# A change to a kernel

A Trainium2 kernel in Tile. Each change is traced through the code before it is run; then its result is given, and at the end why.

## The inputs

From the reference program:

~~~python
D_MODEL = 1024
BATCH = 1
SEQ = 1024
DEPTH = 2
N_MIXERS = 2
N_A = (DEPTH + 1) // 2
N_B = DEPTH // 2
N_META = 16
EXPAND = 2
E_CONV = EXPAND * D_MODEL
CONV_WIDTH = 3
E_MLSTM = EXPAND * D_MODEL
N_HEADS = 4
DV = E_MLSTM // N_HEADS
DK = DV // 2
QK = N_HEADS * DK
CHUNK = 64
RMS_EPS = 1e-6
kernel_name = "hybrid_shortconv_mlstm_interleaved"
_drawn_inputs = setup_inputs
def setup_inputs(seed: int = 0) -> dict:
    key = jax.random.key(seed)
    ks = jax.random.split(key, 12)
    f32 = jnp.float32
    x = jax.random.normal(ks[0], (BATCH, SEQ, D_MODEL), f32)
    meta_tokens = jax.random.normal(ks[1], (N_META, D_MODEL), f32)
    norm_w = 1.0 + 0.05 * jax.random.normal(ks[2], (DEPTH, D_MODEL), f32)
    conv_in_w = jax.random.normal(ks[3], (N_A, D_MODEL, 4 * E_CONV), f32) * D_MODEL ** -0.5
    conv_w = jax.random.normal(ks[4], (N_A, CONV_WIDTH, E_CONV), f32) * CONV_WIDTH ** -0.5
    conv_out_w = jax.random.normal(ks[5], (N_A, E_CONV, D_MODEL), f32) * E_CONV ** -0.5
    n_in = 2 * QK + 3 * E_MLSTM + 2 * N_HEADS
    mlstm_in_w = jax.random.normal(ks[6], (N_B, D_MODEL, n_in), f32) * D_MODEL ** -0.5
    i_bias = 0.1 * jax.random.normal(ks[7], (N_B, N_HEADS), f32)
    f_bias = jnp.linspace(3.0, 6.0, N_HEADS, dtype=f32)[None, :] + 0.1 * jax.random.normal(ks[8], (N_B, N_HEADS), f32)
    mlstm_gate_b = jnp.concatenate([i_bias, f_bias], axis=-1)
    mlstm_head_norm_w = 1.0 + 0.05 * jax.random.normal(ks[9], (N_B, E_MLSTM), f32)
    mlstm_out_w = jax.random.normal(ks[10], (N_B, E_MLSTM, D_MODEL), f32) * E_MLSTM ** -0.5
    final_norm_w = 1.0 + 0.05 * jax.random.normal(ks[11], (D_MODEL,), f32)
    return {"x": x, "meta_tokens": meta_tokens, "norm_w": norm_w, "conv_in_w": conv_in_w,
            "conv_w": conv_w, "conv_out_w": conv_out_w, "mlstm_in_w": mlstm_in_w,
            "mlstm_gate_b": mlstm_gate_b, "mlstm_head_norm_w": mlstm_head_norm_w,
            "mlstm_out_w": mlstm_out_w, "final_norm_w": final_norm_w}
def setup_inputs(seed=0):
    import zlib
    import numpy as np
    out = dict(_drawn_inputs(seed))
    spreads = {}
    factors = {'mlstm_head_norm_w': 4.128}
    for name, (base, spread) in spreads.items():
        noise = np.random.default_rng([zlib.crc32(name.encode()), seed]).standard_normal(out[name].shape)
        drawn = base * np.exp(spread * noise) if base else spread * noise
        out[name] = __import__('jax').numpy.asarray(drawn.astype(out[name].dtype))
    for name, factor in factors.items():
        out[name] = (out[name] * factor).astype(out[name].dtype)
    return out
~~~

## The kernel

This version passes the check below. Parts that the changes do not touch are left out, as marked.

~~~python
from contextlib import ExitStack
from copy import copy
from functools import partial
import concourse.bass as bass
import concourse.tile as tile
from concourse import bass_isa, mybir
from concourse._compat import with_exitstack
F32 = mybir.dt.float32
F16 = mybir.dt.float16
I32 = mybir.dt.int32
AF = mybir.ActivationFunctionType
ALU = mybir.AluOpType
AX = mybir.AxisListType
PSUM = bass.MemoryType.PSUM
DRAM = bass.MemoryType.DRAM
P = 128
D = 1024
KT = D // P
NMETA = 16
SEQ = 1024
TOK = NMETA + SEQ
TH = TOK // 2
NJ = 16
NG = 4
NH = 4
DV = 512
NC = 4
CHUNK = SEQ // NC
EPS = 1e-6
HALF = 512
RISE = 18
SPLIT0 = ((slice(0, 264), slice(264, 528)), (slice(528, 784), slice(784, 1040)))
SPLIT1 = tuple(tuple(slice(NMETA + p * 512 + i * 256, NMETA + p * 512 + (i + 1) * 256) for i in range(2)) for p in range(2))
WT = 12
UT = 7
QKV_SCALE = 2.0 ** -16
TINY = 2.0 ** -100
OPS = ("P1", "P2", "P6", "P5", "P7", "P3", "P4")
PASSES = ((0, 0), (0, 1), (1, 0))
def pair(t, *idx):
    return tuple(x[idx] for x in t)
@with_exitstack
def trunk(ctx, tc, hx, wci, wco, wqk, wv, woz, wg, wmo, cw, nw, gb, hnw, fnw, out):
    nc = tc.nc
    const = ctx.enter_context(tc.tile_pool(name="const", bufs=1))
    small = ctx.enter_context(tc.tile_pool(name="small", bufs=4))
    wraw = ctx.enter_context(tc.tile_pool(name="wraw", bufs=3))
    wsum = ctx.enter_context(tc.tile_pool(name="wsum", bufs=2))
    whl = ctx.enter_context(tc.tile_pool(name="whl", bufs=5))
    big = ctx.enter_context(tc.tile_pool(name="big", bufs=1))
    bounce = ctx.enter_context(tc.tile_pool(name="bounce", bufs=4, space=DRAM))
    spreading = {}
    class Largest:
        def __init__(self, mx, name, k=1):
            if mx.shape[1] > k:
                m1 = small.tile([P, 2], F32, tag="m1", name=f"m0_{name}")[:, :k]
                nc.vector.tensor_reduce(out=m1, in_=mx.rearrange("p (k n) -> p k n", k=k), axis=AX.X, op=ALU.max)
                mx = m1
            self.name, self.all = name, []
            for i in range(k):
                if "psum" in spreading:
                    t = spreading["psum"](f"all_{name}_{i}")[:, :P]
                    nc.tensor.matmul(t, mx[:, i : i + 1].broadcast_to([P, P]), ident, start=True, stop=True)
                else:
                    row = bounce.tile([1, P], F32, tag="row", name=f"row_{name}_{i}")
                    nc.sync.dma_start(row.rearrange("o (p n) -> (o p) n", n=1), mx[:, i : i + 1])
                    t = spreading["pool"].tile([P, P], F32, tag="all", name=f"all_{name}_{i}")
                    nc.sync.dma_start(t, row.partition_broadcast(P))
                self.all.append(t)
        def get(self):
            m1 = small.tile([P, 2], F32, tag="m1", name=f"m1_{self.name}")[:, : len(self.all)]
            for i, t in enumerate(self.all):
                nc.vector.tensor_reduce(out=m1[:, i : i + 1], in_=t, axis=AX.X, op=ALU.max)
            return m1
    def exponent(mx, name):
        m1 = (mx if isinstance(mx, Largest) else Largest(mx, name)).get()
        nc.vector.tensor_scalar(out=m1, in0=m1, scalar1=TINY, scalar2=None, op0=ALU.max)
        e = small.tile([P, 1], I32, tag="e", name=f"e_{name}")
        nc.vector.tensor_scalar(out=e, in0=m1.bitcast(I32), scalar1=0x7F800000, scalar2=None, op0=ALU.bitwise_and)
        return e
    def block_scale(mx, t, name):
        e = exponent(mx, name)
        s = small.tile([P, 1], F32, tag="s", name=f"s_{name}", bufs=8)
        inv = small.tile([P, 1], F32, tag="inv", name=f"inv_{name}", bufs=8)
        nc.vector.tensor_scalar(out=s.bitcast(I32), in0=e, scalar1=-1.0, scalar2=float((254 + t) << 23), op0=ALU.mult, op1=ALU.add)
        nc.vector.tensor_scalar(out=inv.bitcast(I32), in0=e, scalar1=float(t << 23), scalar2=None, op0=ALU.subtract)
        return s, inv
    def times(a, b, name, tag="ds"):
        t = small.tile([P, 1], F32, tag=tag, name=name, bufs=8)
        nc.vector.tensor_scalar(out=t, in0=a, scalar1=b, scalar2=None, op0=ALU.mult)
        return t
    def absmax(out_, in_, axis=AX.X):
        nc.vector.tensor_reduce(out=out_, in_=in_, axis=axis, op=ALU.max, apply_absolute_value=True)
    def split(dst, raw, s, eng=None, only=("hi", "lo")):
        hi, lo = dst
        if "hi" in only:
            if s is None:
                nc.scalar.copy(hi, raw)
            else:
                nc.scalar.activation(hi, raw, AF.Identity, scale=s)
        if "lo" in only:
            if s is None:
                (eng or nc.vector).tensor_tensor(out=lo, in0=raw, in1=hi, op=ALU.subtract)
            else:
                nc.vector.scalar_tensor_tensor(out=lo, in0=raw, scalar=s, in1=hi, op0=ALU.mult, op1=ALU.subtract)
    class Unit:
        def __init__(self, src, name, a21=False, layer=None, plain=False):
            self.src, self.name, self.a21, self.layer, self.plain, self.left = src, name, a21, layer, plain, 5
            self.ops, self.r, self.mx, self.rooms, self.sums, self.raws, self.seen = {}, None, None, {}, [], None, set()
        def put(self, raw, names, tag, only=("hi", "lo")):
            n = raw.shape[1]
            if tag not in self.rooms:
                self.rooms[tag] = tuple(whl.tile([P, 2, 512], F16, tag=x, name=f"{x}{tag}_{self.name}") for x in ("whi", "wlo"))
            t = self.rooms[tag]
            split(pair(t, slice(None), slice(0, n)), raw, self.s, only=only)
            for i, x in enumerate(names):
                self.ops[x] = pair(t, slice(None), i)
        def load(self, which=(0, 1)):
            self.r = self.r or [None, None]
            for i in which:
                r = self.raws[i] if self.raws else wraw.tile([P, 2, 512], F32, tag="raw", name=f"r{i}_{self.name}")
                nc.sync.dma_start(r, self.src[:, 2 * i : 2 * i + 2])
                self.r[i] = r
        def largest(self, which=(0, 1)):
            if self.mx is None:
                self.mx = small.tile([P, 2], F32, tag="mx", name=f"mx_{self.name}")
            for i in which:
                absmax(self.mx[:, i : i + 1], self.r[i].rearrange("p a b -> p (a b)"))
            self.found(which)
        def found(self, which):
            self.seen |= set(which)
            if len(self.seen) == self.mx.shape[1]:
                self.top = Largest(self.mx, self.name)
        def largest_in(self, *quarters):
            if self.mx is None:
                self.mx = small.tile([P, 4], F32, tag="mx4", name=f"mx_{self.name}", bufs=1)
            for i in quarters:
                absmax(self.mx[:, i : i + 1], self.r[i // 2][:, i % 2, :])
            self.found(quarters)
        def scales(self):
            self.s, self.inv = block_scale(self.top, WT, self.name)
            if self.layer is not None:
                self.ds = times(self.inv, inv_u[self.layer], f"ds_{self.name}")
        def sum(self, i):
            (a11, a12), (a21, a22) = ([r[:, x, :] for x in range(2)] for r in self.r)
            if i % 2 == 0:
                self.sums.append(wsum.tile([P, 2, 512], F32, tag="sum", name=f"s{i}_{self.name}"))
            t = self.sums[i // 2]
            s1, s2 = self.sums[0][:, 1, :], self.sums[0][:, 0, :]
            o, a, b, op = ((s1, a21, a22, ALU.add), (s2, s1, a11, ALU.subtract), (t[:, 0, :], a11, a21, ALU.subtract), (t[:, 1, :], a12, s2, ALU.subtract))[i]
            nc.gpsimd.tensor_tensor(out=o, in0=a, in1=b, op=op)
        def operands(self, step, *only):
            only = only or ("hi", "lo")
            if step == "a":
                self.put(self.r[0], ("P1", "P2"), step, only)
            elif step == "b":
                self.put(self.sums[0], ("P6", "P5"), step, only)
            elif step == "c":
                self.put(self.sums[1], ("P7", "P3"), step, only)
            elif self.a21:
                self.put(self.r[1], ("A21", "P4"), step, only)
            else:
                self.put(self.r[1][:, 1:2, :], ("P4",), step, only)
        def stages(self):
            if self.plain:
                for stage in (self.load, self.largest, self.scales):
                    stage()
                    yield
                self.put(self.r[0], ("P1", "P2"), "a")
                yield
                self.put(self.r[1], ("A21", "P4"), "d")
                yield
                return
            if self.r is None:
                self.load()
            if self.mx is None:
                self.largest()
            self.scales()
            for i in range(4):
                self.sum(i)
            yield
            for step in "abcd":
                self.operands(step)
                yield
    class GateUnit:
        def __init__(self, src, name):
            self.src, self.name, self.left = src, name, 2
        def stages(self):
            raw = wraw.tile([P, 2, 512], F32, tag="raw", name=f"raw_{self.name}")[:, 0, :]
            nc.sync.dma_start(raw, self.src)
            mx = small.tile([P, 2], F32, tag="mx", name=f"mx_{self.name}")[:, 0:1]
            absmax(mx, raw)
            self.s, self.inv = block_scale(mx, WT, self.name)
            yield
            self.w = whl.tile([P, 2, 512], F16, tag="whi", name=f"whl_{self.name}").rearrange("p a (k c) -> p (a k) c", c=128)
            split((self.w[:, :, 0:64], self.w[:, :, 64:128]), raw.rearrange("p (k c) -> p k c", c=64), self.s)
            yield
    units = {}
    order = []
    def announce(key, unit, by_steps=True):
        units[key] = unit
        if by_steps:
            order.append(unit)
        else:
            unit.left = 0
    def all_stages():
        for u in order:
            for _ in u.stages():
                u.left -= 1
                yield
    prep = all_stages()
    def step():
        next(prep, None)
    def ready(key):
        u = units[key]
        while u.left:
# ... lines 217 to 221 left out
    class Operands:
        def __init__(self, groups, spare=None, s=None, t1=0):
            self.first = t1
            self.q = [list(q) + [None] for q, _ in groups]
            for q, t in zip(self.q, spare or [q[3] for q in self.q]):
                q[4] = t
            self.dst = [d for _, d in groups]
            self.s = s
        def hi(self, x, i, gs=None):
            for g in gs or range(len(self.q)):
                o, q = self.dst[g][x][0], self.q[g][i]
                if self.s is None:
# ... lines 234 to 236 left out
        def lo(self, x, i, gs=None, eng=None):
            for g in gs or range(len(self.q)):
                (o_hi, o), q = self.dst[g][x], self.q[g][i]
                if self.s is None:
# ... lines 241 to 321 left out
    with tc.tile_pool(name="rise", bufs=1, space=PSUM) as p:
# ... lines 323 to 331 left out
    kept_pool = ctx.enter_context(tc.tile_pool(name="keep", bufs=1, side="right", reuse_waits="tile"))
    l0 = ExitStack()
    spreading["pool"] = l0.enter_context(tc.tile_pool(name="largest", bufs=3, side="right", reuse_waits="tile"))
    nws, inv_u, s_u = [], [], []
    for i in range(2):
        mx = small.tile([P, 1], F32, tag="mx", name=f"mx_nw{i}")
        absmax(mx, nw_sb[:, i, :])
        s, inv = block_scale(mx, UT, f"nw{i}")
# ... lines 340 to 348 left out
    class Rstd:
        def __init__(self, tmp, acc, n, blocks, name, sums=None):
            self.tmp, self.acc, self.n, self.blocks, self.name = tmp, acc, n, blocks, name
            self.sums = acc[:, 1024 - blocks :] if sums is None else sums[:, :blocks]
            self.opened, self.r, self.banks = False, None, set()
# ... lines 354 to 357 left out
        def root(self, blocks=None):
            b = blocks or slice(0, self.blocks)
            if self.r is None:
# ... lines 361 to 378 left out
        def back(self, rs=None):
            at = self.spread()
            rs = self.tmp.tile([P, self.n * self.blocks], F32, name=f"rs_{self.name}") if rs is None else rs
            nc.scalar.copy(rs, at)
            return rs
    class Normed:
        def __init__(self, pool, i, cols, name, spare=None):
            self.i, self.cols = i, cols
            n = cols[0].stop - cols[0].start
            self.rooms = tiles = [pool.tile([P, 2, 2, 2, n], F32, name=f"u32_{name}_{r}") for r in range(2)]
            self.quarters = [[t[:, kh, :, nh, :] for kh in range(2) for nh in range(2)] for t in tiles]
            self.spare = spare or [pool.tile([P, 2, n], F32, name=f"spare_{name}_{r}") for r in range(2)]
# ... lines 391 to 404 left out
    class Squares:
        def __init__(self, pool, w, name):
            self.pool, self.w, self.name = pool, w, name
            self.room = pool.tile([P, 2, 2, w], F32, name=f"ssq_{name}")
            self.sums, self.terms = [None, None], [[], []]
            self.quarters, self.squares = [], []
        def square(self):
            nh, hv = self.quarters.pop(0)
            if self.sums[nh] is not None:
                sq = self.pool.tile([P, 2, self.w], F32, tag="sq", name=f"sq_{self.name}", bufs=3)
# ... lines 415 to 428 left out
    def pool(stack, name, **kw):
        return stack.enter_context(tc.tile_pool(name=name, reuse_waits="tile", **{"bufs": 1, **kw}))
# ... lines 431 to 438 left out
    ps0, ahead = ExitStack(), ExitStack()
    with l0:
        psum = pool(ps0, "ps0", bufs=4, space=PSUM)
        cpp = pool(l0, "cp0", bufs=4, side="right")
# ... lines 443 to 447 left out
        def acc_tile(name):
            return psum.tile([P, 2, 512], F32, tag="acc", name=name)
# ... lines 450 to 467 left out
        with ExitStack() as n0:
# ... lines 469 to 488 left out
            def product(name, *terms):
                acc = acc_tile(f"{name}_xc0")
                for n, (a, b) in enumerate(terms):
                    feed(
                        spans(acc), lambda kt: pair(unit.ops[a], slice(None), slice(kt * P, (kt + 1) * P)),
                        lambda kt, c: pair(u.dst[kt // 2][b], slice(None), kt % 2, c), 4, n == 0,
                    )
                return acc
            with by_hand(mybir.EngineType.PE):
                for kt in range(0, KT, 2):
                    squares(0, (kt, kt + 1))
                    plus(kt, kt + 1)
                    if kt == 2:
                        plus(1, 3)
                    if kt > 0:
                        total(0, (kt + 1,))
                step()
                for kt in range(KT):
                    nc.sync.dma_start(h[:, kt, TH:], hx[:, kt, TH:])
                rstds[0].root()
                squares(1, range(4))
                step()
                plus(0, 1, nc.gpsimd)
                rs0 = rstds[0].back()
                u32.scale(0, rs0, (0,))
                squares(1, (4, 5))
                step()
                plus(2, 3, nc.gpsimd)
                total(1, (1, 3))
                plus(4, 5, nc.gpsimd)
                u32.gain(2, (1,))
                squares(1, (6, 7))
                u32.scale(0, rs0, (1,))
                plus(6, 7)
                u32.scale(2, rs0, (1,), nc.gpsimd)
                total(1, (5, 7))
                step()
                u.hi("P1", 0)
                rstds[1].root()
                u.lo("P1", 0)
                u.hi("P2", 2, (1,))
                rs1 = rstds[1].back()
            with by_hand():
                u.lo("P2", 2, (1,), nc.gpsimd)
                u32.scale(2, rs0, (0,))
                u.hi("P2", 2, (0,))
                u.lo("P2", 2, (0,))
                step()
                unit = take("xc0")
                xt = row_tile("xz", "x_0")
                c11 = product("c11", ("P1", "P1"), ("P2", "P2"))
                c21 = product("c21", ("A21", "P1"), ("P4", "P2"))
                u32.gain(3)
                u32.scale(3, rs1, eng=nc.gpsimd)
                u32.scale(1, rs1)
                u.hi("B12", 1)
                u.lo("B12", 1)
                u.hi("P3", 3)
                u.lo("P3", 3)
                c22 = product("c22", ("A21", "B12"), ("P4", "P3"))
                c12 = product("c12", ("P1", "B12"), ("P2", "P3"))
                nc.scalar.activation(v2(xt[:, 0]), used(c11), AF.Identity, scale=unit.ds)
                step()
                u.t1()
                nc.vector.scalar_tensor_tensor(out=v2(cxr[:, 0]), in0=used(c21), scalar=unit.ds, in1=v2(xt[:, 0]), op0=ALU.mult, op1=ALU.mult)
                u.t2()
                u.t3(nc.gpsimd)
                step()
                u.hi("P6", 4)
                u.lo("P6", 4)
                step()
                u.hi("P5", 0)
                u.lo("P5", 0)
                c2 = copy_out(c22, unit.ds, "c2", "xc0")
                nc.scalar.activation(v2(xt[:, 1]), used(c12), AF.Identity, scale=unit.ds)
                nc.gpsimd.tensor_tensor(out=cxr[:, 1], in0=c2, in1=xt[:, 1], op=ALU.mult)
                u.t4(nc.gpsimd)
                u.hi("P7", 1)
                u.lo("P7", 1)
                step()
# ... lines 569 to 574 stand in the diff
            unit = take(name)
            ops = unit.ops
            ds = unit.ds
            step()
            step()
            def run(x, acc, fresh):
                i = OPS.index(x)
                feed(spans(acc), lambda kt: pair(ops[x], slice(None), slice(kt * P, (kt + 1) * P)), lambda kt, c: pair(uo0[kt // 2][i], slice(None), kt % 2, c), 4, fresh)
            x = acc_tile(f"x_{name}")
            w = acc_tile(f"w_{name}")
            run("P1", x, True)
            p1 = copy_out(x, ds, "p1", name)
            run("P2", w, True)
            on11(w, ds, p1)
            step()
            run("P6", x, False)
            u2 = copy_out(x, ds, "u2", name)
            run("P5", w, True)
            p5 = copy_out(w, ds, "p5", name)
            step()
            run("P7", x, False)
            u3 = copy_out(x, ds, "u3", name)
            nc.gpsimd.tensor_tensor(out=u3, in0=u3, in1=p5, op=ALU.add)
            on22(u3)
            run("P3", w, False)
            on12(w, ds, u2)
            step()
            run("P4", x, False)
            on21(x, ds)
        def axpy(dst, acc, ds, addend):
            nc.vector.scalar_tensor_tensor(out=v2(dst), in0=used(acc), scalar=ds, in1=v2(addend), op0=ALU.mult, op1=ALU.add)
        def conv_tile(j, g, between):
            if j > 0:
                xt = row_tile("xz", f"x_{j}")
                c2 = []
                project(
                    f"xc{j}",
                    lambda acc, ds, p: axpy(xt[:, 0], acc, ds, p),
                    lambda acc, ds, p: (
                        axpy(xt[:, 1], acc, ds, p),
                        nc.gpsimd.tensor_tensor(out=cxr[:, 1], in0=c2[0], in1=xt[:, 1], op=ALU.mult),
                    ),
                    lambda acc, ds: nc.vector.scalar_tensor_tensor(out=v2(cxr[:, 0]), in0=used(acc), scalar=ds, in1=v2(xt[:, 0]), op0=ALU.mult, op1=ALU.mult),
                    lambda t: c2.append(t),
                )
            between()
            if j == NJ - 1:
                for un in range(2):
                    units[f"co3_{un}"].largest()
            yh = row_tile("y", f"y_{j}")
            y = yh.rearrange("p a n -> p (a n)")
            nc.scalar.activation(y, cx[:, 2:], AF.Identity, scale=cw_sb[:, j, 2:3])
            for k in (1, 2):
                nc.vector.scalar_tensor_tensor(out=y, in0=cx[:, 2 - k : 2 - k + TOK], scalar=cw_sb[:, j, 2 - k : 3 - k], in1=y, op0=ALU.mult, op1=ALU.add)
            zt = row_tile("xz", f"z_{j}")
            b2 = []
            def gate(i, acc, ds, p):
                axpy(zt[:, i], acc, ds, p)
                nc.scalar.activation(zt[:, i], zt[:, i], AF.Silu)
                nc.gpsimd.tensor_tensor(out=yh[:, i], in0=yh[:, i], in1=zt[:, i], op=ALU.mult)
                if i == 1:
                    nc.gpsimd.tensor_tensor(out=g[:, 1], in0=b2[0], in1=yh[:, 1], op=ALU.mult)
            project(
                f"zb{j}",
                lambda acc, ds, p: gate(0, acc, ds, p),
                lambda acc, ds, p: gate(1, acc, ds, p),
                lambda acc, ds: nc.vector.scalar_tensor_tensor(out=v2(g[:, 0]), in0=used(acc), scalar=ds, in1=v2(yh[:, 0]), op0=ALU.mult, op1=ALU.mult),
                lambda t: b2.append(t),
            )
        class Lane:
            def __init__(self, ops, new, pieces, quarter):
                self.ops, self.new, self.pieces, self.quarter = ops, new, pieces, quarter
        def add_product(name, groups, inv_g, copies, hook=None, direct_in=None, order=None):
            by_products = isinstance(inv_g, dict)
            taken = {}
            for un, gi in order or [(un, gi) for un in range(2) for gi in range(len(groups))]:
                lanes = groups[gi]
                if un not in taken:
                    unit = units.pop(f"{name}_{un}") if by_products else take(f"{name}_{un}")
                    taken[un] = unit.ops, None if by_products else times(unit.inv, inv_g, f"ds_{name}_{un}")
# ... lines 655 to 691 left out
                run("P1", lanes, x, True)
                via_copy(lanes, x, 0, 0, "p1")
                done("P1")
                run("P2", lanes, w, True)
                direct(lanes, w, 0, 0)
                done("P2", (0, 0))
                run("P6", lanes, x, False)
                via_copy(lanes, x, 0, 1, "u2")
                done("P6")
                if len(lanes) == 1 and not order:
                    w = tiles("v")
                run("P5", lanes, w, True)
                direct(lanes, w, 1, 1)
                done("P5")
                run("P7", lanes, x, False)
                via_copy(lanes, x, 1, 1, "u3")
                done("P7", (1, 1))
                run("P3", lanes, w, False)
                direct(lanes, w, 0, 1)
                done("P3", (0, 1))
                run("P4", lanes, x, False)
                direct(lanes, x, 1, 0)
                done("P4", (1, 0))
        def whole_lane(ops, m):
            return Lane(
                ops, lambda name: used(acc_tile(name)),
                lambda acc: [[(acc[:, c], m, slice(c * QW, (c + 1) * QW), True) for c in range(2)]],
                lambda un, mh, nh: v2(h[:, mh * 4 + un * 2 + m, cols[nh]]),
            )
        def part_lane(ops, split):
            n = split[0].stop - split[0].start
            return Lane(
                ops, lambda name: acc_tile(name)[:, :, :n],
                lambda acc: [[(acc[:, m], m, slice(None), True)] for m in range(2)],
                lambda un, mh, nh: h[:, mh * 4 + un * 2 : mh * 4 + un * 2 + 2, split[nh]],
            )
        def copy_two(acc, ds, name):
            n = acc.shape[2]
            t = cpp.tile([P, 528], F32, tag="cp", name=name)[:, : 2 * n].rearrange("p (a n) -> p a n", a=2)
            nc.scalar.activation(t, acc, AF.Identity, scale=ds)
            return t
        def ops_in(t):
            return {x: pair(t, slice(None), i) for i, x in enumerate(OPS)}
        part_ops = [{x: pair(uo0[0][i], slice(None), slice(None), c) for i, x in enumerate(OPS)} for c in (slice(0, 264), slice(264, 520))]
        def conv_out(G, inv_g):
            add_product(f"co{G}", [[whole_lane(ops_in(gt), m) for m in range(2)]], inv_g, copy_two)
        def group_ops(G, g32, mxg):
            s, inv = block_scale(mxg, WT, f"g{G}")
            if G == 3:
                flat = g32.rearrange("p e a n -> p e (a n)")
                for cs, ops in zip(SPLIT0, part_ops):
                    moving_ops([([flat[:, 2 * kh : 2 * kh + 2, c] for kh in range(2) for c in cs], ops)], s, nc.gpsimd)
            else:
                moving_ops([([g32[:, 2 * kh : 2 * kh + 2, i, :] for kh in range(2) for i in range(2)], ops_in(gt))], s)
            return inv
        pending = None
        invs = {}
        def between():
            if pending is not None:
                invs[pending[0]] = group_ops(*pending)
        for j in range(NJ):
            jj = j % 4
            if jj == 0:
                g_new = tmp.tile([P, 4, 2, TH], F32, tag="g32", name=f"g32_{j}")
                m_new = small.tile([P, 4], F32, tag="mxg", name=f"mxg_{j}", bufs=2)
            if j == NJ - 1:
                early = pool(ahead, "ahead", side="right")
                for un in range(2):
                    unit = units[f"co3_{un}"]
                    unit.raws = [early.tile([P, 2, 512], F32, name=f"early_{un}_{i}") for i in range(2)]
                    unit.load()
            conv_tile(j, g_new[:, jj], between)
            absmax(m_new[:, jj : jj + 1], g_new[:, jj].rearrange("p a n -> p (a n)"))
            if pending is not None:
                G = pending[0]
                pending = None
                if G < 2:
                    conv_out(G, invs[G])
            if jj == 3:
                pending = (j // 4, g_new, m_new)
# ... lines 772 to 777 stand in the diff
        uo = tuple(ub.tile([P, 7, 4, HALF], F16, name=f"u1_{x}") for x in ("hi", "lo"))
        um = ub.tile([P, KT, 48], F16, name="um")
        nc.gpsimd.memset(um, 0.0)
        u_ops = {x: pair(uo, slice(None), i) for i, x in enumerate(OPS)}
        meta = slice(0, NMETA)
        halves = [slice(NMETA, NMETA + HALF), slice(NMETA + HALF, TOK)]
        free = [t for ops in uo0[0] for t in ops]
        def kept_tile(dtype=F16, n=TOK):
            t = free.pop().rearrange("p a n -> p (a n)")
            return (t.bitcast(F32) if dtype == F32 else t)[:, :n]
        kt_ = tuple([kept_tile() for _ in range(2)] for _ in range(2))
        qt = tuple([kept_tile(n=SEQ) for _ in range(2)] for _ in range(2))
        qd = {c: kept_tile(F32, 2 * CHUNK).rearrange("p (a n) -> p a n", a=2) for c in range(1, NC)}
        spots = [kept_tile(F32, TOK // 2) for _ in range(3)]
        w_tiles = [t[:, :HALF] for t in spots]
        def kept_at(which, mh, nh):
            t, off = {"k": (kt_, NMETA), "q": (qt, 0)}[which]
            return tuple(x[mh][:, off + nh * HALF : off + (nh + 1) * HALF] for x in t)
        qkv = const.tile([P, 1], F32, name="qkv")
        nc.vector.memset(qkv, QKV_SCALE)
        def keep(dst, t, eng=None):
            nc.scalar.copy(dst[0], t)
            (eng or nc.gpsimd).tensor_tensor(out=dst[1], in0=t, in1=dst[0], op=ALU.subtract)
        def keep_acc(dst, acc):
            nc.scalar.activation(dst[0], acc, AF.Copy, scale=QKV_SCALE)
            nc.vector.scalar_tensor_tensor(out=dst[1], in0=acc, scalar=QKV_SCALE, in1=dst[0], op0=ALU.mult, op1=ALU.subtract)
        def plain(ops, mh, kt, sl=slice(0, P)):
            x = (("P1", "P2"), ("A21", "P4"))[mh][kt // 4]
            o = (kt % 4) * P
            return pair(ops[x], slice(None), slice(o + sl.start, o + sl.stop))
        def meta_products(ops, pm, opened=False):
            for mh in range(2):
                for kt in range(KT):
                    w = plain(ops, mh, kt)
                    first, last = mh == 0 and kt == 0, mh == 1 and kt == KT - 1
                    mm(pm[:, mh * 48 : (mh + 1) * 48], w[0], um[:, kt, :], first and not opened, False)
                    mm(pm[:, mh * 48 : mh * 48 + NMETA], w[1], um[:, kt, 0:NMETA], False, last)
        def meta_keys(pm, name):
            pm = pm.rearrange("p (m n) -> p m n", m=2)
            k32 = small.tile([P, 2, NMETA], F32, tag="k32", name=name, bufs=2)
            nc.scalar.activation(k32, pm[:, :, 32:48], AF.Identity, scale=qkv)
            nc.vector.scalar_tensor_tensor(out=k32, in0=pm[:, :, 0:NMETA], scalar=qkv, in1=k32, op0=ALU.mult, op1=ALU.add)
            for mh in range(2):
                keep(tuple(x[mh][:, :NMETA] for x in kt_), k32[:, mh])
        dram = l1.enter_context(tc.tile_pool(name="dram1", bufs=1, space=DRAM))
        e_d = dram.tile([NH, TOK], F32, name="e_d")
        m_d = dram.tile([NH, TOK], F32, name="m_d")
        i_d = dram.tile([NH, TOK], F32, name="i_d")
        blocks = [(NMETA + b * P, P) for b in range(8)] + [(0, NMETA)]
        acol, wcol, decay = (
            spots[2][:, start : start + a * n].rearrange("p (a n) -> p a n", a=a)
            for start, a, n in ((CHUNK + P, 9, NH), (CHUNK + P + 9 * NH, 9, NH), (CHUNK + P + 18 * NH, NH, NC - 2))
        )
        def decays(hd, room):
            dec = room[:, : SEQ - CHUNK].rearrange("p (c n) -> p c n", c=NC - 1)
            nc.sync.dma_start(room[:, : SEQ - CHUNK], i_d[hd : hd + 1, NMETA + CHUNK :].partition_broadcast(P))
            return dec
        def room(x):
            t = uo[0][:, OPS.index(x)]
            return t[:, 0:2], t[:, 2:4]
        units["co3_1"].rooms = {"a": room("P7"), "b": room("P4"), "c": room("P3"), "d": room("P6")}
        ds3 = {}
        for un in range(2):
            unit = units[f"co3_{un}"]
            if un == 0:
                ready("co3_0")
            else:
                unit.scales()
                for i in range(4):
                    unit.sum(i)
                unit.operands("a")
                unit.operands("d")
            ds = times(unit.inv, invs[3], f"ds_co3_{un}")
            for part in range(2):
                ds3[un, part] = ds
        ahead.close()
        g_unit = take("g")
        dsg = times(g_unit.inv, inv_u[1], "dsg")
        nt = pool(l0, "nt1", side="right")
        sqs = [Squares(nt, 264 - 8 * part, f"b{part}") for part in range(2)]
# ... lines 858 to 867 left out
        rstds, rs, at = [None, None], [None, None], [None, None]
# ... lines 869 to 872 left out
        def totals(part, nh, then=None, behind=0):
            if rstds[part] is None:
                rstds[part] = Rstd(nt, flat(acc_tile(f"psm{part}")), (88, 128)[part], (6, 4)[part], f"b{part}")
            fillers.extend([lambda: None] * behind)
            for nh in (nh,) if then is None else (nh, then):
# ... lines 878 to 932 left out
        with by_hand(mybir.EngineType.PE):
# ... lines 934 to 1017 left out
            sq_rooms = [nt.tile([P, 2, 264], F32, tag="sq", name=f"d_{i}", bufs=3).rearrange("p a n -> p (a n)").bitcast(F16) for i in range(3)]
# ... lines 1019 to 1106 left out
        ps0.close()
        psum = pool(l1, "ps1", bufs=4, space=PSUM)
    one = pool(l1, "one1")
    def acc_tile(name):
        return psum.tile([P, 512], F32, tag="acc", name=name)
    def s_tile(name):
        return psum.tile([P, 512], F32, tag="s", name=name)
    spreading["psum"] = s_tile
    tmp = pool(l1, "tmp1")
    def w_tile(name):
        return tmp.tile([P, HALF], F32, tag="w", name=name, bufs=4)
# ... lines 1118 to 1206 left out
    def score_units(hd, s_q, s_k):
        mx = small.tile([P, 2, 2], F32, tag="mxqk", name=f"mxqk{hd}", bufs=1)
        for i, t in enumerate((qt, kt_)):
            for mh in range(2):
                absmax(mx[:, i, mh : mh + 1], t[0][mh])
        mq = Largest(mx.rearrange("p a b -> p (a b)"), f"qk{hd}", 2).get()
        nc.vector.tensor_scalar(out=mq, in0=mq, scalar1=2.0 ** -40, scalar2=None, op0=ALU.max)
        e = small.tile([P, 2], I32, tag="eqk", name=f"eqk{hd}", bufs=1)
        nc.vector.tensor_scalar(out=e, in0=mq.bitcast(I32), scalar1=0x7F800000, scalar2=None, op0=ALU.bitwise_and)
        c = small.tile([P, 3], F32, tag="cqs", name=f"cqs{hd}", bufs=2)
        for i, top in enumerate((14 + 254, -11 + 254)):
            nc.vector.tensor_scalar(out=c[:, i : i + 1].bitcast(I32), in0=e[:, i : i + 1], scalar1=-1.0, scalar2=float(top << 23), op0=ALU.mult, op1=ALU.add)
        c_q, c_s, c_p = (c[:, i : i + 1] for i in range(3))
        nc.vector.tensor_tensor(out=c_p, in0=c_q, in1=c_s, op=ALU.mult)
        kq = small.tile([P, 1], F32, tag="kq", name=f"kq{hd}", bufs=2)
# ... lines 1222 to 1226 left out
    def rows3(t, src, cols, sc=None):
        hi, lo = t[0:NMETA, cols], t[64 : 64 + NMETA, cols]
        if sc is None:
# ... lines 1230 to 1235 left out
    def values(hd, at, during):
        v = tuple(at.tile([P, 8, DV], F16, name=f"v{x}_{hd}") for x in ("hi", "lo"))
        kv = small.tile([P, 2], F32, tag="kv", name=f"kv{hd}", bufs=2)
# ... lines 1239 to 1271 left out
        km = small.tile([P, 1], F32, tag="km", name=f"km{hd}", bufs=2)
        nc.vector.tensor_tensor(out=km, in0=kv[:, 0:1], in1=kv[:, 1:2], op=ALU.min)
        fix = small.tile([P, 2], F32, tag="fix", name=f"fix{hd}", bufs=2)
# ... lines 1275 to 1277 left out
    class Attention:
        def __init__(self, hd, at, ac, units):
            self.hd, self.at, self.ac = hd, at, ac
            self.c_q, self.c_s, self.c_p, self.kq = units
            self.er, self.acc, self.p, self.qdc, self.kw, self.st = {}, {}, {}, {}, {}, {}
            self.num = [None] * NC
            self.s32 = n32[1][:, 0:2, :]
            self.nsum = at.tile([P, 2], F32, name=f"nsum{hd}")
# ... lines 1286 to 1305 left out
        def decayed_queries(self, c):
            t = tuple(self.at.tile([P, 2, CHUNK], F16, tag=f"qd{x}", name=f"qd{x}{self.hd}_{c}", bufs=2) for x in ("hi", "lo"))
            split(t, qd[c], self.c_q)
            self.qdc[c] = t
        def weights(self, c):
# ... lines 1311 to 1330 left out
            p = tuple(at.tile([P, CHUNK + P], F16, tag=f"p{x}", name=f"p{x}{hd}_{c}", bufs=3) for x in ("hi", "lo"))
# ... lines 1332 to 1343 left out
        def state(self, v, c):
# ... lines 1345 to 1362 left out
            t = tuple(at.tile([P, 2, DV], F16, tag=f"st{x}", name=f"st{x}{hd}_{c}", bufs=2) for x in ("hi", "lo"))
# ... lines 1364 to 1377 left out
            nk = at.tile([P, 2], F32, tag="nk", name=f"nk{hd}_{c}", bufs=2)
# ... lines 1379 to 1451 left out
    class Gates:
        def __init__(self, hd, zt, mxh):
            self.hd, self.zt, self.mxh = hd, zt, mxh
# ... lines 1455 to 1497 left out
    def last_products(gates, zp, gp):
# ... lines 1499 to 1550 left out
        def total(part, nh, term=None):
            term = sums[part, nh] if term is None else term
# ... lines 1553 to 1558 left out
        def gain(part, kt, nh=None):
            for k in (kt, kt + 1):
                o = place(k, slice(part * HALF, (part + 1) * HALF) if nh is None else quarter(part, nh))[:, 0]
# ... lines 1562 to 1710 left out
    for hd in range(NH):
        with ExitStack() as st:
# ... lines 1713 to 1722 left out
            zp = pool(st, f"zp{hd}", bufs=8)
            mxh = small.tile([P, 8], F32, tag="mxh", name=f"mxh{hd}", bufs=2)
# ... lines 1725 to 1793 left out
~~~

## The check

Each version is built for the chip and then run in the instruction-level simulator with its race detector on. The run must end, and the outputs must be finite and agree with the reference within bounds. A version can fail by a data race, a semaphore race, a deadlock, NaN or inf, wrong values, a read of memory that it has not written, or a refusal by the build. The simulator fills memory that was never written with NaN and refuses most reads of bytes that still belong to an earlier tile. Tile gives a tile its slot at its first write; tiles of one tag take their slots in the order in which the code first writes them, while other ready work may be reordered; a deadlock over slots is found when the kernel is built. The race detector takes semaphore waits and drains, with what follows from them, as order. Queue order serves between TensorE's matmuls and transposes, except in the row-tile case below; on another engine it does not order a compute instruction's write after an earlier compute instruction's read, whatever the distance. It also counts as data races, when nothing orders them, two engines on one PSUM bank and 32-partition quadrant, reads included; two matmuls from different row tiles of one tiling mode into one bank and quadrant; and two Pool instructions in which different Q7 cores both read or both write the same 16 partitions, the cores being counted from each operand's start partition. A wait on an engine's compute instruction covers its earlier compute instructions. Most reads of SBUF or PSUM bytes last written under another tensor's name are refused, padding included.

## Change 1, to the kernel above

~~~diff
--- before.py
+++ after.py
@@ -569,6 +569,9 @@
                 step()
                 u.hi("P4", 2)
                 u.lo("P4", 2)
+        ps0.close()
+        psum = pool(ps0, "ps0m", bufs=3, space=PSUM)
+        spreading["psum"] = lambda name: psum.tile([P, P], F32, tag="s", name=name, bufs=2)
         tmp = pool(t0, "tmp0")
         gt = tuple(tmp.tile([P, 7, 2, TH], F16, name=f"g_{x}") for x in ("hi", "lo"))
         def project(name, on11, on12, on21, on22):
@@ -772,6 +775,9 @@
         between()
         conv_out(2, invs[2])
         t0.close()
+        ps0.close()
+        psum = pool(ps0, "ps0e", bufs=4, space=PSUM)
+        del spreading["psum"]
         l1 = ExitStack()
         ctx.push(l1)
         ub = pool(l1, "ub1")
~~~

### Trace

1. Hunk 1, before `tmp`: closes `ps0` (four `acc` tiles of [P,2,512] F32), opens `ps0m` with `bufs=3` on the same stack, and sets `spreading["psum"]` to tag `s`, [P,P] F32, `bufs=2`. Hunk 2, after `t0.close()`: closes `ps0m`, opens `ps0e` with `bufs=4`, deletes the key.

2. Banks. An `acc` tile has 2*512*4 = 4 KiB per partition, two banks. Before: 4*2 = 8. In `ps0m`: 3*2 for `acc`, plus two `s` tiles padded to one bank each, 8 in all. In `ps0e`: 8 again. The space fits.

3. Names. `acc_tile` and the lambda both look up `psum` when called, so they follow each rebinding. After hunk 2 the key is gone, and `Largest` uses `spreading["pool"]` until `spreading["psum"] = s_tile`, as before. `l0` still holds the "largest" pool then.

4. Is the new `Largest` path legal and right? `nc.tensor.matmul(t, mx[:, i : i + 1].broadcast_to([P, P]), ident, start=True, stop=True)` gives out[m,n] = sum over k of mx[k]*ident[k,n] = mx[n], in every partition. It goes to PSUM, and VectorE reads one PSUM input in `get`. The Trainium skill (PSUM) lets VectorE read there, and each tile has its own bank. The definition of `ident` is in lines left out; layer 1 uses the same expression. Values are sound.

5. How long does an `s` tile live? From the matmul in `Largest.__init__` to the `tensor_reduce` in `get()`, which `exponent` calls from `scales()`. For an ordinary unit, `largest()` and `scales()` stand side by side in the first stage: one tile at a time. `group_ops` goes through `block_scale` and also reads at once. Two slots serve for j = 0, 1, up to 14.

6. Last trip, j = 15. `conv_tile` runs `for un in range(2): units[f"co3_{un}"].largest()`. `raws` gives each unit two halves, `seen` reaches {0, 1}, and `found` makes a `Largest` for each. Tile `all_co3_0_0` takes one slot, `all_co3_1_0` the other. Neither is read here. For co3_1 the read is the explicit `unit.scales()` after `t0.close()`; for co3_0 it is its own stage, finished at the latest by `ready("co3_0")`.

7. Which third tile is wanted meanwhile? `project("zb15", ...)` makes five `step()` calls, and a unit has five stages, so each project prepares about one unit ahead; the announcing order is left out. Independently of that, `between()` after the loop finds pending group 3 and calls `group_ops(3, ...)`, whose `block_scale(mxg, ...)` wants an `s` tile. co3_1's tile is certainly still held. The co2 units have still to be taken in `conv_out(2)`, so with one unit of lead co3_0's stages have not run either. The old tag `all` had `bufs=3`: two held and one passing through.

8. Could the scheduler pull co3's reduction forward to free a slot? That reduction writes a tile of tag `m1` in `small`. The third `Largest` writes its own `m1` earlier in the code, and tiles of one tag are first written in code order. That earlier `m1` needs the third `s` tile, which needs a co3 release, which needs the later `m1`. The circle is closed.

9. The `acc` count, from j = 4. `conv_out(0)` uses one group with two `whole_lane`s. Each lane keeps `x` from `run("P1", lanes, x, True)` to `P4` and `w` from `P2` to `P3`: four `acc` tiles against three slots. `tiles` itself is left out. The second lane's `w` must wait for another tile's release. In the printed order that release comes only after later products: the first lane's `w` after `P3`, and `x` after `P4`. If the scheduler let lane 0 run through first, the slot could free; the order of matmuls inside `run` is not printed. In code order it is a second circular wait, earlier in the program.

10. Other places: `project` holds only `x` and `w`, two of three slots. Closing pools makes successors wait for earlier users, and `ps0e` opens after `conv_out(2)`, with no reader of the old tiles left except that of `top` of co3_1. It would be read after `ps0m` is closed, but the slot circle precedes that.

11. Weighing: both reduced counts, three `acc` and two `s`, lead to a wait for slots, and the `m1` order removes the escape for the second. The build is forecast to find a deadlock over slots.

Verdict before the run: it deadlocks (chance of passing: 4 in 100).

### Result

The version deadlocked.

~~~text
DeadlockException: Deadlock detected!
Tile r1_co2_1_9035 (needed by I-9036, InstDMACopy from kernel.py::122) is waiting for a slot of tag 'raw' of pool 'wraw' (bufs=3); all of that tag's slots are held by r0_co2_0_8752, r0_co2_1_9033, r1_co2_0_8754.
Tile all_co2_0_0_8761 (needed by I-8762, InstMatmult from kernel.py::63) is waiting for a slot of tag 's' of pool 'ps0m' (bufs=2); all of that tag's slots are held by all_co3_0_0_8738, all_co3_1_0_8745.
If the tiles on a line above must be live at the same time, raise bufs= for their tag or give some of them another tag.
  line 1795, in kernel: with tile.TileContext(nc, schedule_with_timeline_sim=True) as tc:
~~~

## Trying a fix

Steps 6 to 8 found the two holders: all_co3_0_0_8738 and all_co3_1_0_8745 hold both `s` slots; by the message all_co2_0_0_8761 waits, and the `raw` line follows from it. These two `Largest` tiles can live outside `ps0m`, in `spreading["pool"]`, which also does away with step 10's late read.

~~~diff
--- before.py
+++ after.py
@@ -623,6 +623,8 @@
             between()
             if j == NJ - 1:
+                in_psum = spreading.pop("psum")
                 for un in range(2):
                     units[f"co3_{un}"].largest()
+                spreading["psum"] = in_psum
             yh = row_tile("y", f"y_{j}")
             y = yh.rearrange("p a n -> p (a n)")
~~~

Only the two co3 maxima return to the DRAM bounce, where tag `all` has three slots, as in the passing kernel. Every other maximum in this stretch stays in PSUM and is likely read at once, so two `s` slots serve, and none outlives `ps0m`. The message names no `acc` tile, so `conv_out(0)` likely got through three slots. The risk left is `conv_out(2)` with that count, or a left-out user of `Largest` across the pool change. Chance of passing: 85 in 100.

The patched version passed the check.

The run confirms that the build no longer deadlocks and the outputs agree; it was not run on a chip. The patch cures the fault: both long-held tiles leave `ps0m`. It gives up the PSUM path for the two co3 maxima only. That a read after `ps0m` closes would fail on its own was not tested. "Likely read at once" and the `conv_out(0)` remark lean on left-out lines.

## Why change 1 failed

Tiles of one tag are first written in code order; that is Tile's rule, and it bars the escape from the wait that the slot count makes: the reductions that would free the co3 tiles write `m1` tiles that come later in code than the `m1` that the waiting unit writes in `get()`, and that one needs the missing `s` slot. The slot counts come from the code. Before the change tag `all` with `bufs=3` protected these lines: two tiles held, one passing through, in a pool that outlives them.

On a chip. The build stops while the instructions are being ordered, so no program exists and nothing reaches a chip.

The trace in hindsight. The forecast of a deadlock was right, and steps 6 and 8 decided it.

Step 7 takes group 3's `mxg` as the third request. The message shows an earlier one, from co2_0, prepared right after the co3 maxima.

Step 9's "second circular wait, earlier in the program" is false: the patched version keeps `bufs=3` for `acc` and builds. That step rested on the left-out `tiles` and `run`. Step 11 carries the error on where it counts the three `acc` slots towards the deadlock.

Step 10's late read of `top` cannot arise in the patched version, where the co3 tiles lie in the `largest` pool. The printed code shows such a read after `ps0m` closes only for co3_1, in `unit.scales()`; for co3_0 it depends on left-out lines.

To carry over. When a change moves tiles to a pool with fewer slots, list the tiles made early and read late, and count them against the new `bufs` together with the next short-lived tile. Then check whether tag order of the tiles their readers write bars an early release.
